# A change to a kernel

A Trainium2 kernel in Tile. Each change is traced through the code before it is run; then its result is given, and at the end why.

## The inputs

From the reference program:

~~~python
D_MODEL = 1024
BATCH = 1
SEQ = 1024
DEPTH = 1
D_MIX = D_MODEL
D_CONV = D_MIX // 2
CONV_GROUPS = 8
D_GLA = D_MIX - D_CONV
GLA_HEADS = 4
HEAD_V = D_GLA // GLA_HEADS
HEAD_K = HEAD_V // 2
D_GLA_K = GLA_HEADS * HEAD_K
GATE_RANK = 16
GATE_NORMALIZER = 16.0
CHUNK = 64
D_FF = 2816
CONV_WIDTH = 3
EPS = 1e-6
SPLIT_SIZES = (D_CONV, D_CONV, D_CONV,
               D_GLA_K, D_GLA_K, D_GLA, D_GLA,
               GATE_RANK, GATE_RANK)
D_IN = sum(SPLIT_SIZES)
N_MIXERS = 2
RMS_EPS = 1e-6
MLA_HEADS = 8
QK_NOPE_DIM = 128
QK_ROPE_DIM = 64
V_HEAD_DIM = 128
Q_LORA_RANK = 384
KV_LORA_RANK = 256
ROPE_THETA = 10000.0
Q_BLOCK = 128
MLA_WIDTH = MLA_HEADS * V_HEAD_DIM
MLA_QK_DIM = QK_NOPE_DIM + QK_ROPE_DIM
MLA_IN_WIDTH = Q_LORA_RANK + KV_LORA_RANK + QK_ROPE_DIM + MLA_WIDTH
HYENA_WIDTH = D_MODEL
HYENA_ORDER = 2
SHORT_CONV = 3
POS_EMB_DIM = 33
POS_BANDS = (POS_EMB_DIM - 1) // 2
FILTER_HIDDEN = 64
N_DIRS = 2
DECAY_TARGET = 1e-2
FAST_DECAY_PCT = 0.3
def setup_inputs(seed=0):
    out = dict(first_inputs(seed))
    for name, value in second_inputs(seed + 1).items():
        if name != "x":
            out[name + "_2"] = value
    return out
def setup_inputs(seed=0):
    import zlib
    import numpy as np
    out = dict(_drawn_inputs(seed))
    spreads = {}
    factors = {'gate_bias_fwd': 4.613,
     'gate_bias_bwd': 4.299,
     'l0_norm_2': 8.0,
     'l0_q_norm_2': 8.0,
     'l0_kv_norm_2': 8.0,
     'final_norm_2': 5.9}
    for name, (base, spread) in spreads.items():
        noise = np.random.default_rng([zlib.crc32(name.encode()), seed]).standard_normal(out[name].shape)
        drawn = base * np.exp(spread * noise) if base else spread * noise
        out[name] = jnp.asarray(drawn.astype(out[name].dtype))
    for name, factor in factors.items():
        out[name] = (out[name] * factor).astype(out[name].dtype)
    return out
~~~

## The kernel

This version passes the check below.

~~~python
import math
from contextlib import ExitStack
import concourse.bass as bass
import concourse.tile as tile
from concourse import mybir
from concourse.masks import make_identity
from concourse._compat import with_exitstack
F32 = mybir.dt.float32
F32R = mybir.dt.float32r
I32 = mybir.dt.int32
AF = mybir.ActivationFunctionType
ALU = mybir.AluOpType
AX = mybir.AxisListType
PSUM = bass.MemoryType.PSUM
DRAM = bass.MemoryType.DRAM
P = 128
L = 1024
D = 1024
NB = L // P
KT = D // P
D_CONV = 512
GLA_HEADS = 4
DK = 64
DV = 128
CHUNK = 64
NCH = L // CHUNK
D_FF = 2816
FF_T = D_FF // P
EPS = 1e-6
HEADS = 8
NOPE = 128
ROPE = 64
VD = 128
Q_RANK = 384
KV_RANK = 256
QT = Q_RANK // P
KVT = KV_RANK // P
SCALE = (NOPE + ROPE) ** -0.5
OFF_GB, OFF_GC, OFF_GV = 0, 512, 1024
OFF_Q, OFF_K, OFF_V, OFF_GO, OFF_LR = 1536, 1792, 2048, 2560, 3072
UNITS = ((0, 1, 2), (3, 4, 5), (6, 7))
class Block:
    def __init__(self, tc, a):
        self.tc, self.nc, self.a = tc, tc.nc, a
    def pool(self, ctx, name, bufs=1, **kw):
        return ctx.enter_context(self.tc.tile_pool(name=name, bufs=bufs, reuse_waits="tile", **kw))
    def psum(self, name="ps"):
        return self.ps.tile([P, 1024], F32, tag="ps", name=name)
    def bank(self, tag, name):
        return self.ps.tile([P, 512], F32, tag=tag, name=name)
    def split(self, src, hi, lo, scale=None):
        nc = self.nc
        if scale is None:
            nc.scalar.copy(hi, src)
            nc.vector.tensor_tensor(lo, src, hi.bitcast(F32), ALU.subtract)
        else:
            nc.scalar.activation(hi, src, AF.Copy, scale=scale)
            nc.vector.scalar_tensor_tensor(lo, src, scale, hi.bitcast(F32), ALU.mult, ALU.subtract)
    def mm3(self, out, lh, ll, rh, rl, start, stop):
        mm = self.nc.tensor.matmul
        mm(out, lh, rh, start=start, stop=False)
        mm(out, lh, rl, start=False, stop=False)
        mm(out, ll, rh, start=False, stop=stop)
    def rstd(self, ss, n, w=1):
        nc = self.nc
        ms = self.small.tile([P, 8], F32, tag="ms", name="ms")
        nc.vector.tensor_scalar(ms[:, :w], ss, 1.0 / n, EPS, ALU.mult, ALU.add)
        r = self.small.tile([P, 8], F32, tag="rstd", name="rstd")
        nc.gpsimd.tensor_tensor(r[:, :w], ms[:, :w], self.mhalf[:, :w], ALU.pow)
        return r
    def sumsq(self, src, junk):
        ss = self.small.tile([P, 1], F32, tag="ss", name="ss")
        self.nc.scalar.activation(junk, src, AF.Square, accum_out=ss)
        return ss
    def rows(self, *srcs):
        held = []
        def get():
            held.extend(self.row(s) for s in srcs if len(held) < len(srcs))
            return held
        return get
    def row(self, src, tag="grow", bufs=2):
        g = self.pp.tile([P, src.shape[-1]], F32, tag=tag, name="grow", bufs=bufs)
        self.nc.sync.dma_start(g, src.partition_broadcast(P))
        return g
    def weight(self, src, kt, m, view=None, pool=None):
        nc = self.nc
        v = lambda t: t[:, :kt * m].rearrange("p (k m) -> p k m", k=kt)
        raw = v(self.wp.tile([P, 1024], F32, tag="wr", name="wr"))
        if view is None:
            nc.sync.dma_start(raw, src.rearrange("(k p) m -> p k m", p=P))
        else:
            for k in range(kt):
                nc.sync.dma_start(view(raw[:, k]), src[k])
        pool, bufs = (pool, KT) if pool else (self.wp, 3)
        hi = v(pool.tile([P, 1024], F32R, tag="wh", name="wh", bufs=bufs))
        lo = v(pool.tile([P, 1024], F32R, tag="wl", name="wl", bufs=bufs))
        self.split(raw, hi, lo)
        return hi, lo
    def cm_half(self, ps, w, j, m=P):
        for k in range(KT):
            self.mm3(ps[:m], w[0][:, k], w[1][:, k], self.xh[j][:, k], self.xl[j][:, k], k == 0, k == KT - 1)
    def chan_major(self, src, m=P):
        w = self.weight(src, KT, m)
        ps = self.psum("ps_cm")
        for j in range(2):
            self.cm_half(ps[:, j * 512:(j + 1) * 512], w, j, m)
        return ps
    def norm(self, xb, g, hn):
        r = self.rstd(self.sumsq(xb, hn), D)
        self.nc.vector.scalar_tensor_tensor(hn, xb, r[:, :1], g, ALU.mult, ALU.mult)
    def to_x(self, hn, b):
        ps = self.psum("ps_t")
        for k in range(KT):
            self.nc.tensor.transpose(ps[:, k * P:(k + 1) * P], hn[:, k * P:(k + 1) * P], self.ident)
        s = slice((b % 4) * P, (b % 4 + 1) * P)
        self.split(ps.rearrange("p (k t) -> p k t", k=KT), self.xh[b // 4][:, :, s], self.xl[b // 4][:, :, s])
    def drain(self, n=None):
        while self.pending and n != 0:
            self.pending.pop(0)()
            n = None if n is None else n - 1
    def stream(self, ks, fetch, mult, post, name):
        seq = [(u, x) for u in range(len(UNITS)) for x in range(len(ks))]
        ahead = 2
        ops = {f: fetch(UNITS[f[0]], ks[f[1]]) for f in seq[:ahead]}
        at = 0
        for u, unit in enumerate(UNITS):
            x = 0
            while x < len(ks):
                n = ahead if x == 0 else 1
                for f in seq[at + ahead:at + ahead + n]:
                    if f not in ops:
                        ops[f] = fetch(UNITS[f[0]], ks[f[1]])
                if x == 0:
                    self.drain(len(UNITS[u - 1]) if u else 0)
                    ps = [self.psum(name) for _ in unit]
                for i in range(len(unit)):
                    for y in range(x, x + n):
                        mult(ps[i], ops[u, y], i, unit[i], y == 0, y == len(ks) - 1)
                x, at = x + n, at + n
                self.drain(1)
            self.drain()
            steps = [post(b, p_) for b, p_ in zip(unit, ps)]
            self.pending = [f for fs in zip(*steps) for f in fs]
    def outproj(self, act, w, order, post):
        def fetch(unit, k):
            n = len(unit) * P
            raw = self.sp.tile([P, 3 * P], F32, tag="ar", name="ar", bufs=3)[:, :n]
            self.nc.sync.dma_start(raw, act[k * P:(k + 1) * P, unit[0] * P:unit[0] * P + n])
            ah = self.pp.tile([P, 3 * P], F32R, tag="ah", name="ah", bufs=3)
            al = self.pp.tile([P, 3 * P], F32R, tag="al", name="al", bufs=3)
            self.split(raw, ah[:, :n], al[:, :n])
            return (ah, al) + tuple(t[:, 0] for t in w(k))
        def mult(ps, ops, i, b, first, last):
            ah, al, wh, wl = ops
            s = slice(i * P, (i + 1) * P)
            for j in range(2):
                c = slice(j * 512, (j + 1) * 512)
                self.mm3(ps[:, c], ah[:, s], al[:, s], wh[:, c], wl[:, c], first, last)
        self.stream(order, fetch, mult, post, "ps_o")
    def setup(self):
        nc, c, a = self.nc, self.const, self.a
        self.ident = c.tile([P, P], F32, name="ident")
        make_identity(nc, self.ident)
        self.identr = c.tile([P, P], F32R, name="identr")
        nc.vector.tensor_copy(self.identr, self.ident)
        self.mhalf = c.tile([P, 8], F32, name="mhalf")
        nc.vector.memset(self.mhalf, -0.5)
    def columns(self):
        nc, c, a = self.nc, self.const, self.a
        rows = self.pp.tile([P, 2, P], F32, tag="rows", name="rows")
        nc.vector.memset(rows, 0.0)
        nc.sync.dma_start(rows[:88, 0], a["conv_ffn"][0, 0:2].rearrange("w (t p) -> (w t) p", p=P))
        nc.sync.dma_start(rows[88:100, 0], a["conv_a"][0].rearrange("w (t p) -> (w t) p", p=P))
        nc.sync.dma_start(rows[100:104, 0, :DK], a["gate_bias_fwd"].rearrange("o (h p) -> (o h) p", p=DK))
        nc.sync.dma_start(rows[100:104, 0, DK:], a["gate_bias_bwd"].rearrange("o (h p) -> (o h) p", p=DK))
        nc.sync.dma_start(rows[104:105, 0], a["gla_head_norm"])
        nc.sync.dma_start(rows[:44, 1], a["conv_ffn"][0, 2:3].rearrange("w (t p) -> (w t) p", p=P))
        ps = self.psum("ps_cols")
        for i in range(2):
            nc.tensor.transpose(ps[:, i * P:(i + 1) * P], rows[:, i], self.ident)
        cols = c.tile([P, 2 * P], F32, name="cols")
        nc.vector.tensor_copy(cols, ps[:, :2 * P])
        cf = lambda w, t: cols[:, w * 44 + t:w * 44 + t + 1] if w < 2 else cols[:, P + t:P + t + 1]
        self.conv_ffn = cf
        self.conv_a = lambda w, t: cols[:, 88 + w * 4 + t:88 + w * 4 + t + 1]
        self.gate_bias = lambda h: cols[:, 100 + h:101 + h]
        self.head_norm = cols[:, 104:105]
    def mixer_in(self):
        nc, a = self.nc, self.a
        with ExitStack() as ctx:
            pp = self.pp = self.pool(ctx, "p0")
            self.ps = self.pool(ctx, "ps0", bufs=2, space=PSUM)
            xs, hs = {}, {}
            def load(b):
                xs[b] = pp.tile([P, D], F32, tag="xb", name="xb", bufs=4)
                nc.sync.dma_start(xs[b], a["x"][0, b * P:(b + 1) * P])
            def norm(b):
                hs[b] = pp.tile([P, D], F32, tag="hn", name="hn", bufs=2)
                self.norm(xs[b], g, hs[b])
            load(0)
            wv = pp.tile([P, KT, 512], F32, name="wv")
            wvh = pp.tile([P, KT, 512], F32R, name="wvh")
            wvl = pp.tile([P, KT, 512], F32R, name="wvl")
            src = a["w_in"][0].rearrange("(k p) c -> p k c", p=P)[:, :, OFF_V:OFF_V + 512]
            g = self.row(a["norm_mix_pre"][0], bufs=1)
            for k in range(0, KT, 2):
                nc.sync.dma_start(wv[:, k:k + 2], src[:, k:k + 2])
            load(1)
            norm(0)
            self.to_x(hs[0], 0)
            for k in range(KT):
                self.split(wv[:, k], wvh[:, k], wvl[:, k])
            for b in range(NB):
                if b + 2 < NB:
                    load(b + 2)
                if b + 1 < NB:
                    norm(b + 1)
                    self.to_x(hs[b + 1], b + 1)
                ps = self.bank("v", "ps_v")
                s = slice((b % 4) * P, (b % 4 + 1) * P)
                for k in range(KT):
                    self.mm3(ps, self.xh[b // 4][:, k, s], self.xl[b // 4][:, k, s], wvh[:, k], wvl[:, k], k == 0, k == KT - 1)
                nc.scalar.copy(self.vt[:, b], ps)
            self.columns()
    def mixer(self):
        nc, tc, a = self.nc, self.tc, self.a
        w_in = a["w_in"][0]
        vt = self.vt
        with ExitStack() as ctx:
            pp = self.pp = self.pool(ctx, "p1")
            self.ps = self.pool(ctx, "ps1", bufs=3, space=PSUM)
            def gbank(name):
                return self.ps.tile([P, 512], F32, tag="g", name=name, bufs=5)
            def halves(off, m=P):
                w = self.weight(w_in[:, off:off + m], KT, m)
                for j in range(2):
                    ps = self.bank("cm", "ps_cm")
                    self.cm_half(ps, w, j, m)
                    yield j, slice(j * 512, (j + 1) * 512), ps
            lr3 = pp.tile([96, L], F32R, tag="lr3", name="lr3")
            raw = self.wp.tile([P, 1024], F32, tag="wr", name="wr")[:, :KT * 32].rearrange("p (k m) -> p k m", k=KT)
            nc.sync.dma_start(raw, w_in[:, OFF_LR:OFF_LR + 32].rearrange("(k p) m -> p k m", p=P))
            whl = self.wp.tile([P, 1024], F32R, tag="wh", name="wh")[:, :KT * 64].rearrange("p (k m) -> p k m", k=KT)
            self.split(raw, whl[:, :, :32], whl[:, :, 32:])
            for j in range(2):
                c = slice(j * 512, (j + 1) * 512)
                ps = self.bank("cm", "ps_cm")
                for k in range(KT):
                    for x in (self.xh, self.xl):
                        nc.tensor.matmul(ps[:64], whl[:, k], x[j][:, k], start=x is self.xh and k == 0,
                                         stop=x is self.xl and k == KT - 1)
                lr = pp.tile([32, 512], F32, tag="sc", name="lr", bufs=2)
                nc.scalar.copy(lr, ps[32:64])
                nc.vector.tensor_tensor(lr, ps[:32], lr, ALU.add)
                nc.scalar.copy(lr3[0:32, c], lr)
                nc.vector.tensor_tensor(lr3[32:64, c], lr, lr3[0:32, c].bitcast(F32), ALU.subtract)
                nc.scalar.copy(lr3[64:96, c], lr)
            graw = pp.tile([32, 512], F32, tag="sc", name="graw", bufs=2)
            nc.vector.memset(graw, 0.0)
            gv = graw.rearrange("r (h e d) -> r h e d", h=GLA_HEADS, e=2)
            nc.sync.dma_start(gv[0:16, :, 0], a["gate_up_fwd"][0].rearrange("r (h d) -> r h d", h=GLA_HEADS))
            nc.sync.dma_start(gv[16:32, :, 1], a["gate_up_bwd"][0].rearrange("r (h d) -> r h d", h=GLA_HEADS))
            g3 = pp.tile([96, 512], F32R, tag="g3", name="g3")
            nc.scalar.copy(g3[0:32], graw)
            nc.scalar.copy(g3[32:64], graw)
            nc.vector.tensor_tensor(g3[64:96], graw, g3[0:32].bitcast(F32), ALU.subtract)
            masks = []
            for sgn, (r0, c0) in ((1, (0, 64)), (-1, (64, 0))):
                m = pp.tile([P, P], F32, tag="ones", name="maskf")
                nc.gpsimd.memset(m, 1.0)
                nc.gpsimd.affine_select(out=m, in_=m, pattern=[[sgn, P]], compare_op=ALU.is_ge,
                                        fill=0.0, base=0, channel_multiplier=-sgn)
                nc.vector.memset(m[r0:r0 + 64, c0:c0 + 64], 0.0)
                mi = pp.tile([P, P], I32, name=f"mask{sgn}")
                nc.vector.tensor_copy(mi, m)
                masks.append(mi)
            smask = pp.tile([P, NCH, CHUNK], F32, name="smask")
            nc.vector.memset(smask, 1.0)
            nc.vector.memset(smask[:64, :, 0:1], 0.0)
            nc.vector.memset(smask[64:, :, CHUNK - 1:CHUNK], 0.0)
            sm = smask.rearrange("p c i -> p (c i)")
            sz = []
            for i in range(2):
                t = pp.tile([P, 512], F32, name=f"sz{i}")
                nc.gpsimd.memset(t, 0.0)
                sz.append(t)
            dd = {}
            def evac(nm, t, off, func, scale=1.0):
                d = dd[nm, t] = self.dram.tile([P, L], F32, name=f"{nm}d{t}")
                for j, c, ps in halves(off + t * P):
                    ev = pp.tile([P, 512], F32, tag="ev", name="ev", bufs=2)
                    nc.scalar.activation(ev, ps, func, scale=scale)
                    nc.sync.dma_start(d[:, c], ev)
            def qk(t):
                evac("q", t, OFF_Q, AF.Copy, DK ** -0.5)
                evac("k", t, OFF_K, AF.Copy)
            def conv(t):
                gc = pp.tile([P, L], F32, tag="cv", name="cv")
                for j, c, ps in halves(OFF_GC + t * P):
                    nc.scalar.copy(gc[:, c], ps)
                for j, c, ps in halves(OFF_GV + t * P):
                    nc.vector.tensor_tensor(gc[:, c], ps, gc[:, c], ALU.mult)
                acc = pp.tile([P, L], F32, tag="ca", name="ca")
                nc.scalar.activation(acc, gc, AF.Copy, scale=self.conv_a(1, t))
                nc.vector.scalar_tensor_tensor(acc[:, 1:], gc[:, :-1], self.conv_a(0, t), acc[:, 1:], ALU.mult, ALU.add)
                nc.vector.scalar_tensor_tensor(acc[:, :-1], gc[:, 1:], self.conv_a(2, t), acc[:, :-1], ALU.mult, ALU.add)
                for j, c, ps in halves(OFF_GB + t * P):
                    ev = pp.tile([P, 512], F32, tag="ev", name="ev", bufs=2)
                    nc.vector.tensor_tensor(ev, ps, acc[:, c], ALU.mult)
                    nc.sync.dma_start(self.y1[t * P:(t + 1) * P, c], ev)
            c3 = lambda t: t.rearrange("p (c i) -> p c i", c=NCH)
            half = [slice(0, 512), slice(512, 1024)]
            def front(h):
                t1 = pp.tile([P, L], F32, tag="t1", name="t1")
                la = pp.tile([P, L], F32, tag="la", name="la")
                for c in half:
                    ps = gbank("ps_g")
                    nc.tensor.matmul(ps, g3[:, h * P:(h + 1) * P], lr3[:, c], start=True, stop=True)
                    nc.scalar.activation(t1[:, c], ps, AF.Abs, bias=self.gate_bias(h))
                    nc.vector.tensor_scalar(la[:, c], ps, self.gate_bias(h), 0.0, ALU.add, ALU.min)
                nc.scalar.activation(t1, t1, AF.Exp, scale=-1.0)
                nc.scalar.activation(t1, t1, AF.Ln, bias=1.0)
                nc.vector.tensor_tensor(la, la, t1, ALU.subtract)
                cum = pp.tile([P, L], F32, tag="t1", name="cum")
                nc.vector.tensor_tensor_scan(cum[:64], sm[:64], la[:64], 0.0, ALU.mult, ALU.add)
                nc.vector.tensor_tensor_scan(cum[64:, ::-1], sm[64:, ::-1], la[64:, ::-1], 0.0, ALU.mult, ALU.add)
                e1 = pp.tile([P, L], F32, tag="e1", name="e1", bufs=2)
                e2 = pp.tile([P, L], F32, tag="e2", name="e2")
                e3 = pp.tile([P, L], F32, tag="la", name="e3")
                dec = self.small.tile([P, NCH], F32, tag="dec", name="dec", bufs=2)
                cc = c3(cum)
                lf, lb = cc[:64, :, CHUNK - 1:CHUNK], cc[64:, :, 0:1]
                iv = 1.0 / 16.0
                nc.vector.tensor_tensor(c3(e3)[:64], lf.to_broadcast([64, NCH, CHUNK]), cc[:64], ALU.subtract)
                nc.vector.tensor_tensor(c3(e3)[64:], lb.to_broadcast([64, NCH, CHUNK]), cc[64:], ALU.subtract)
                nc.scalar.activation(e3, e3, AF.Exp, scale=iv)
                nc.scalar.activation(e2, cum, AF.Exp, scale=-iv)
                nc.scalar.activation(e1, cum, AF.Exp, scale=iv)
                nc.scalar.activation(dec[:64].rearrange("p (c o) -> p c o", o=1), lf, AF.Exp, scale=iv)
                nc.scalar.activation(dec[64:].rearrange("p (c o) -> p c o", o=1), lb, AF.Exp, scale=iv)
                qk2 = []
                r = slice((h % 2) * 64, (h % 2 + 1) * 64)
                for nm in ("q", "k"):
                    t = pp.tile([P, L], F32, tag=nm + "2", name=nm + "2")
                    nc.sync.dma_start(t[:64], dd[nm, h // 2][r])
                    nc.sync.dma_start(t[64:], dd[nm, h // 2][r])
                    qk2.append(t)
                q2, k2 = qk2
                nc.vector.tensor_tensor(e3, e3, k2, ALU.mult)
                nc.vector.tensor_tensor(e2, e2, k2, ALU.mult)
                nc.vector.tensor_tensor(e1, e1, q2, ALU.mult)
                return e1, e2, e3, dec
            def states(h, qin, kin, kout, dec):
                hv = slice(h * DV, (h + 1) * DV)
                kt = pp.tile([P, NB, P], F32, tag="kt", name="kt")
                kv = pp.tile([P, NCH, DV], F32, tag="kv", name="kv")
                kv4 = kv.rearrange("p (b e) d -> p b e d", e=2)
                for g in (0, 1):
                    ps = gbank("ps_kt")
                    for b in range(4):
                        nc.tensor.transpose(ps[:, b * P:(b + 1) * P], kout[:, (g * 4 + b) * P:(g * 4 + b + 1) * P], self.ident)
                    nc.scalar.copy(kt[:, g * 4:g * 4 + 4].rearrange("p b d -> p (b d)"), ps)
                sc = []
                for g in (0, 1):
                    for e in (0, 1):
                        ps = gbank("ps_kv")
                        r = slice(e * 64, (e + 1) * 64)
                        for b in range(4):
                            nc.tensor.matmul(ps[:, b * DV:(b + 1) * DV], kt[r, g * 4 + b], vt[r, g * 4 + b, hv], start=True, stop=True)
                        nc.scalar.copy(kv4[:, g * 4:g * 4 + 4, e], ps.rearrange("p (b d) -> p b d", b=4))
                    for e in (0, 1):
                        ps = gbank("ps_s")
                        r = slice(e * 64, e * 64 + 64)
                        for b in range(4):
                            s = slice((g * 4 + b) * P, (g * 4 + b + 1) * P)
                            nc.tensor.matmul(ps[:, b * P:(b + 1) * P], kin[r, s], qin[r, s], start=True, stop=True)
                        nc.vector.copy_predicated(sz[e].rearrange("p (b i) -> p b i", b=4),
                                                  masks[e].rearrange("p (o i) -> p o i", o=1).to_broadcast([P, 4, P]),
                                                  ps.rearrange("p (b i) -> p b i", b=4))
                    t = pp.tile([P, 512], F32, tag="sc", name="sc", bufs=2)
                    nc.vector.tensor_tensor(t, sz[0], sz[1], ALU.add)
                    sc.append(t)
                st = pp.tile([P, NCH, DV], F32, tag="st", name="st")
                nc.gpsimd.memset(st[:64, 0], 0.0)
                nc.gpsimd.memset(st[64:, NCH - 1], 0.0)
                for i in range(NCH - 1):
                    for lo, c, n in ((0, i, i + 1), (64, NCH - 1 - i, NCH - 2 - i)):
                        r = slice(lo, lo + 64)
                        nc.vector.scalar_tensor_tensor(st[r, n], st[r, c], dec[r, c:c + 1], kv[r, c], ALU.mult, ALU.add)
                return sc, st
            def outputs(h, qin, sc, st):
                hv = slice(h * DV, (h + 1) * DV)
                on = pp.tile([P, NB, DV], F32, tag="kt", name="on")
                for g in (0, 1):
                    po = gbank("ps_og")
                    for b in range(4):
                        nc.tensor.matmul(po[:, b * DV:(b + 1) * DV], sc[g][:, b * P:(b + 1) * P], vt[:, g * 4 + b, hv],
                                         start=b == 0, stop=False, skip_group_check=True)
                    for i in range(8):
                        r, c = slice((i % 2) * 64, (i % 2 + 1) * 64), g * 8 + i
                        nc.tensor.matmul(po[r, (i // 2) * DV:(i // 2 + 1) * DV], qin[:, c * CHUNK:(c + 1) * CHUNK], st[:, c],
                                         start=False, stop=True, skip_group_check=True)
                    o = on[:, g * 4:g * 4 + 4]
                    nc.scalar.activation(o.rearrange("p b d -> p (b d)"), po, AF.Square)
                    ss = self.small.tile([P, 4], F32, tag="ss8", name="ss8", bufs=2)
                    nc.vector.reduce_sum(ss, o, axis=AX.X)
                    r4 = self.rstd(ss, DV, 4)
                    nc.vector.tensor_tensor(o, po.rearrange("p (b d) -> p b d", b=4),
                                            r4[:, :4].rearrange("p (b o) -> p b o", o=1).to_broadcast([P, 4, DV]), ALU.mult)
                for g in (0, 1):
                    ps = gbank("ps_ot")
                    for b in range(4):
                        nc.tensor.transpose(ps[:, b * P:(b + 1) * P], on[:, g * 4 + b], self.ident)
                    c = half[g]
                    sg = pp.tile([P, 512], F32, tag="sg", name="sg", bufs=1)
                    nc.sync.dma_start(sg, dd["go", h][:, c])
                    nc.vector.scalar_tensor_tensor(sg, ps, self.head_norm, sg, ALU.mult, ALU.mult)
                    nc.sync.dma_start(self.y1[D_CONV + h * P:D_CONV + (h + 1) * P, c], sg)
            go = lambda t: evac("go", t, OFF_GO, AF.Silu)
            qk(0)
            f = front(0)
            qk(1)
            go(0)
            go(1)
            go(2)
            go(3)
            for h in range(GLA_HEADS):
                with tc.high_priority():
                    sc, st = states(h, *f)
                    qin = f[0]
                    if h + 1 < GLA_HEADS:
                        f = front(h + 1)
                    outputs(h, qin, sc, st)
                conv(h)
    def residual(self, b, ps, x_in, x_out, rows):
        nc = self.nc
        g_post, g_pre = rows()
        t = self.tp.tile([P, D], F32, tag="t", name="t", bufs=3)
        xr = self.pp.tile([P, D], F32, tag="xr", name="xr", bufs=3)
        def scale():
            nc.sync.dma_start(xr, x_in[b * P:(b + 1) * P])
            r = self.rstd(self.sumsq(ps, t), D)
            nc.vector.scalar_tensor_tensor(t, ps, r[:, :1], g_post, ALU.mult, ALU.mult)
        def add():
            nc.vector.tensor_tensor(xr, t, xr, ALU.add)
            nc.sync.dma_start(x_out[b * P:(b + 1) * P], xr)
            self.norm(xr, g_pre, t)
        return scale, add, lambda: self.to_x(t, b)
    def conv_mlp(self):
        nc, a = self.nc, self.a
        w_up = a["w_up"][0]
        for i in range(FF_T):
            tiles = (i, FF_T + i)
            ws, pss = [], []
            for t in tiles:
                ws.append(self.weight(w_up[:, t * P:(t + 1) * P], KT, P))
                if i:
                    pss.append(self.psum("ps_cm"))
                    for j in range(2):
                        self.cm_half(pss[-1][:, j * 512:(j + 1) * 512], ws[-1], j)
            if not i:
                self.drain(2)
                pss = [self.psum("ps_cm") for _ in tiles]
                for j in range(2):
                    for w, ps in zip(ws, pss):
                        self.cm_half(ps[:, j * 512:(j + 1) * 512], w, j)
                    self.drain()
            acc = []
            for t, ps in zip(tiles, pss):
                y = self.pp.tile([P, L], F32, tag="yc", name="yc", bufs=6)
                nc.scalar.activation(y, ps, AF.Copy, scale=self.conv_ffn(1, t))
                nc.vector.scalar_tensor_tensor(y[:, 1:], ps[:, :-1], self.conv_ffn(0, t), y[:, 1:], ALU.mult, ALU.add)
                nc.vector.scalar_tensor_tensor(y[:, :-1], ps[:, 1:], self.conv_ffn(2, t), y[:, :-1], ALU.mult, ALU.add)
                acc.append(y)
            nc.scalar.activation(acc[0], acc[0], AF.Silu)
            nc.vector.tensor_tensor(acc[1], acc[0], acc[1], ALU.mult)
            nc.sync.dma_start(self.gd[i * P:(i + 1) * P], acc[1])
    def rope(self, x1, x2, o1, o2, cos, sin, tmp):
        tt = self.nc.vector.tensor_tensor
        tt(o1, x1, cos, ALU.mult)
        tt(tmp, x2, sin, ALU.mult)
        tt(o1, o1, tmp, ALU.subtract)
        tt(o2, x1, sin, ALU.mult)
        tt(tmp, x2, cos, ALU.mult)
        tt(o2, o2, tmp, ALU.add)
    def mla_in(self):
        nc, a, pp = self.nc, self.a, self.pp
        w = a["l0_w_in_2"]
        gq = self.row(a["l0_q_norm_2"], tag="gq", bufs=1)
        gkv = self.row(a["l0_kv_norm_2"], tag="gkv", bufs=1)
        cos = pp.tile([P, NB, 32], F32, name="cos")
        sin = pp.tile([P, NB, 32], F32, name="sin")
        nc.sync.dma_start(cos, a["cos"].rearrange("(b p) f -> p b f", p=P))
        nc.sync.dma_start(sin, a["sin"].rearrange("(b p) f -> p b f", p=P))
        ch, cl = self.ch, self.cl
        W = Q_RANK + KV_RANK + ROPE
        NC = QT + KVT
        def post(b, p_):
            kv = p_[:, 512:512 + KV_RANK]
            pe = p_[:, 512 + KV_RANK:512 + KV_RANK + ROPE]
            cn = pp.tile([P, NC * P + P], F32, tag="cn", name="cn", bufs=3)
            def norms():
                r1 = self.rstd(self.sumsq(p_[:, :Q_RANK], cn[:, :Q_RANK]), Q_RANK)
                r2 = self.rstd(self.sumsq(kv, cn[:, Q_RANK:NC * P]), KV_RANK)
                ro = cn[:, NC * P:]
                tmp = pp.tile([P, 32], F32, tag="rt", name="rt", bufs=2)
                self.rope(pe[:, :32], pe[:, 32:], ro[:, :32], ro[:, 32:64], cos[:, b], sin[:, b], tmp)
                nc.vector.tensor_copy(ro[:, 64:], ro[:, :64])
                nc.vector.scalar_tensor_tensor(cn[:, :Q_RANK], p_[:, :Q_RANK], r1[:, :1], gq, ALU.mult, ALU.mult)
                nc.vector.scalar_tensor_tensor(cn[:, Q_RANK:NC * P], kv, r2[:, :1], gkv, ALU.mult, ALU.mult)
            def turn():
                pt = self.psum("ps_ct")
                for k in range(NC + 1):
                    nc.tensor.transpose(pt[:, k * P:(k + 1) * P], cn[:, k * P:(k + 1) * P], self.ident)
                bs = slice(b * P, (b + 1) * P)
                self.split(pt[:, :NC * P].rearrange("p (k t) -> p k t", k=NC), ch[:, :, bs], cl[:, :, bs])
                self.split(pt[:, NC * P:(NC + 1) * P], self.ka[:, bs], self.kb[:, bs])
            return norms, turn
        def mult(ps, ops, i, b, first, last):
            s = slice((b % 4) * P, (b % 4 + 1) * P)
            k, wh, wl = ops
            lh, ll = self.xh[b // 4][:, k, s], self.xl[b // 4][:, k, s]
            self.mm3(ps[:, :Q_RANK], lh, ll, wh[:, 0, :Q_RANK], wl[:, 0, :Q_RANK], first, last)
            self.mm3(ps[:, 512:512 + W - Q_RANK], lh, ll, wh[:, 0, Q_RANK:], wl[:, 0, Q_RANK:], first, last)
        self.stream(list(range(KT)), lambda unit, k: (k,) + self.weight(w[k * P:(k + 1) * P, :W], 1, W), mult, post, "ps_c")
        def gate(t):
            ps = self.chan_major(w[:, W + t * P:W + (t + 1) * P])
            ev = pp.tile([P, L], F32, tag="evg", name="evg", bufs=2)
            nc.scalar.activation(ev, ps, AF.Silu)
            nc.sync.dma_start(self.sgd[t], ev)
        uq = a["l0_w_uq_2"].rearrange("(k p) (h e) -> k p h e", p=P, h=HEADS)
        def q_pe(g, u):
            if u == 0:
                self.wpe = self.weight([uq[k, :, g * 4:g * 4 + 4, NOPE:] for k in range(QT)], QT, 256,
                                       lambda t: t.rearrange("p (h e) -> p h e", h=4))
            wh, wl = self.wpe
            ps = self.psum("ps_tk")
            for i in range(4):
                s = slice((u * 4 + i) * P, (u * 4 + i + 1) * P)
                for k in range(QT):
                    self.mm3(ps[:, i * 256:(i + 1) * 256], ch[:, k, s], cl[:, k, s], wh[:, k], wl[:, k], k == 0, k == QT - 1)
            x = ps.rearrange("p (b h e) -> p b h e", b=4, h=4)
            rp = pp.tile([P, 4, 4, ROPE], F32, tag="rp", name="rp")
            tmp = pp.tile([P, 4, 4, 32], F32, tag="rpt", name="rpt")
            bc = lambda t: t[:, u * 4:u * 4 + 4].rearrange("p b (o f) -> p b o f", o=1).to_broadcast([P, 4, 4, 32])
            self.rope(x[..., :32], x[..., 32:], rp[..., :32], rp[..., 32:], bc(cos), bc(sin), tmp)
            hl = pp.tile([P, 16, 2, ROPE], F32R, tag="hl", name="hl")
            self.split(rp.rearrange("p b h e -> p (b h) e"), hl[:, :, 0], hl[:, :, 1], SCALE)
            def turn(h2):
                pt = self.ps.tile([P, 1024], F32R, tag="ps", name="ps_pt")
                for h in range(2):
                    for i in range(4):
                        nc.tensor.transpose(pt[:, (h * 4 + i) * P:(h * 4 + i + 1) * P],
                                            hl[:, i * 4 + h2 * 2 + h].rearrange("p e d -> p (e d)"), self.identr)
                ev = pp.tile([P, 1024], F32, tag="evg", name="evp", bufs=2)
                nc.scalar.copy(ev, pt.bitcast(F32))
                for h in range(2):
                    nc.sync.dma_start(self.qpd[g * 4 + h2 * 2 + h][:, u * 512:(u + 1) * 512], ev[:, h * 512:(h + 1) * 512])
            return [lambda: turn(0), lambda: turn(1)]
        gate(0)
        self.drain(2)
        gate(1)
        self.drain()
        for i in range(4):
            self.pending = q_pe(i // 2, i % 2)
            gate(2 + i)
            self.drain()
        gate(6)
        gate(7)
    def attention(self):
        nc, pp, a = self.nc, self.pp, self.a
        heads, scores, units, vs = {}, {}, {}, {}
        wuq, wukv = a["l0_w_uq_2"], a["l0_w_ukv_2"]
        ukv = wukv.rearrange("(k p) (h e) -> k p h e", p=P, h=HEADS)
        ch, cl = self.ch, self.cl
        def prepare(h, alloc):
            q = [pp.tile([P, 2, 512], F32R, tag="q", name="q", bufs=3) for _ in range(2)]
            k = pp.tile([P, 2, L], F32R, tag="k", name="k", bufs=2)
            qp = pp.tile([P, L], F32R, tag="qp", name="qp", bufs=2)
            nc.gpsimd.dma_start(qp, self.qpd[h])
            if h % 2 == 0:
                for x in range(2):
                    vs[h + x] = pp.tile([P, 2, NB, VD], F32R, tag="v", name="v", bufs=3)
            heads[h] = q, k, qp, vs[h], [None, None]
            w = {}
            def proj(nm, src, k0, kn, j, scale, out):
                if j == 0:
                    w[nm] = self.weight(src, kn, P)
                ps = alloc()
                for x in range(kn):
                    c = slice(j * 512, (j + 1) * 512)
                    self.mm3(ps, w[nm][0][:, x], w[nm][1][:, x], ch[:, k0 + x, c], cl[:, k0 + x, c], x == 0, x == kn - 1)
                self.split(ps, out[:, 0], out[:, 1], scale)
            def values(u):
                if u == 0:
                    w["v"] = self.weight([ukv[x, :, h:h + 2, NOPE:] for x in range(KVT)], KVT, 256,
                                         lambda t: t.rearrange("p (h e) -> p h e", h=2))
                ps = alloc()
                for i in range(2):
                    s = slice((u * 2 + i) * P, (u * 2 + i + 1) * P)
                    for x in range(KVT):
                        self.mm3(ps[:, i * 256:(i + 1) * 256], ch[:, QT + x, s], cl[:, QT + x, s], w["v"][0][:, x], w["v"][1][:, x],
                                 x == 0, x == KVT - 1)
                p4 = ps.rearrange("p (b h e) -> p h b e", b=2, h=2)
                for x in range(2):
                    self.split(p4[:, x], vs[h + x][:, 0, u * 2:u * 2 + 2], vs[h + x][:, 1, u * 2:u * 2 + 2])
            wq = wuq[:, h * (NOPE + ROPE):h * (NOPE + ROPE) + NOPE]
            wk = wukv[:, h * (NOPE + VD):h * (NOPE + VD) + NOPE]
            kc = lambda j: k[:, :, j * 512:(j + 1) * 512]
            steps = [lambda: proj("k", wk, QT, KVT, 0, None, kc(0)), lambda: proj("k", wk, QT, KVT, 1, None, kc(1)),
                     lambda: proj("q", wq, 0, QT, 0, SCALE, q[0]), lambda: proj("q", wq, 0, QT, 1, SCALE, q[1])]
            if h % 2 == 0:
                steps += [lambda u=u: values(u) for u in range(4)]
            return steps
        def score(g):
            h, b = divmod(g, NB)
            q, k, qp = heads[h][:3]
            q, s, sl = q[b // 4], slice(b * P, (b + 1) * P), slice((b % 4) * P, (b % 4 + 1) * P)
            ps = self.psum("ps_s")
            for j in range(2):
                c = slice(j * 512, (j + 1) * 512)
                nc.tensor.matmul(ps[:, c], q[:, 0, sl], k[:, 0, c], start=True, stop=False)
                nc.tensor.matmul(ps[:, c], q[:, 0, sl], k[:, 1, c], start=False, stop=False)
                nc.tensor.matmul(ps[:, c], q[:, 1, sl], k[:, 0, c], start=False, stop=False)
                nc.tensor.matmul(ps[:, c], qp[:, s], self.ka[:, c], start=False, stop=False)
                nc.tensor.matmul(ps[:, c], qp[:, s], self.kb[:, c], start=False, stop=True)
            nm = self.small.tile([P, 1], F32, tag="nm", name="nm")
            nc.vector.reduce_max(nm, ps, axis=AX.X, negate=True)
            e = pp.tile([P, L], F32, tag="e", name="e", bufs=3)
            sm = self.small.tile([P, 1], F32, tag="sm", name="sm")
            nc.scalar.activation(e, ps, AF.Exp, bias=nm, accum_out=sm)
            rs = self.small.tile([P, 1], F32, tag="rs", name="rs")
            nc.vector.reciprocal(rs, sm)
            nc.gpsimd.tensor_scalar(e, e, rs, 1.0, ALU.mult, ALU.mult)
            scores[g] = e
        def probs(g):
            e = scores.pop(g)
            u, i = divmod(g, 2)
            if i == 0:
                units[u] = (pp.tile([P, NB, 256], F32R, tag="pth", name="pth", bufs=3),
                            pp.tile([P, NB, 256], F32R, tag="ptl", name="ptl", bufs=2))
            pt = self.psum("ps_pt")
            for kt in range(NB):
                nc.tensor.transpose(pt[:, kt * P:(kt + 1) * P], e[:, kt * P:(kt + 1) * P], self.ident)
            s = slice(i * P, (i + 1) * P)
            self.split(pt.rearrange("p (k t) -> p k t", k=NB), units[u][0][:, :, s], units[u][1][:, :, s])
        def values(u):
            h, w = divmod(u, 4)
            v, sg = heads[h][3:]
            j = w // 2
            c = slice(j * 512, (j + 1) * 512)
            if w % 2 == 0:
                heads[h, "po"] = self.ps.tile([P, 512], F32, tag="po", name="po", bufs=1)
                sg[j] = pp.tile([P, 512], F32, tag="sg", name="sg", bufs=2)
                nc.sync.dma_start(sg[j], self.sgd[h][:, c])
            po = heads[h, "po"]
            pth, ptl = units.pop(u)
            for kt in range(NB):
                self.mm3(po[:, (w % 2) * 256:(w % 2 + 1) * 256], v[:, 0, kt], v[:, 1, kt], pth[:, kt], ptl[:, kt],
                         kt == 0, kt == NB - 1)
            if w % 2:
                nc.vector.tensor_tensor(sg[j], po, sg[j], ALU.mult)
                nc.sync.dma_start(self.y2[h * P:(h + 1) * P, c], sg[j])
        def spread(h):
            st = prepare(h, lambda: self.ps.tile([P, 512], F32, tag="pj", name="ps_pj", bufs=1))
            k0, k1, q0, q1 = st[:4]
            v = st[4:] or [None] * 4
            return [k0, k1, q0, v[0], q1, v[1], v[2], v[3]]
        for f in prepare(0, lambda: self.psum("ps_pj")[:, :512]):
            f()
        n = HEADS * NB
        score(0)
        score(1)
        for g in range(n):
            h, b = divmod(g, NB)
            if b == 0:
                steps = spread(h + 1) if h + 1 < HEADS else [None] * NB
            if g + 2 < n:
                score(g + 2)
            probs(g)
            if g % 2 == 0 and g >= 2:
                values(g // 2 - 1)
            if steps[b]:
                steps[b]()
        values(n // 2 - 1)
    def final(self, b, ps, g):
        nc = self.nc
        def post():
            xr = self.pp.tile([P, D], F32, tag="xr", name="xr", bufs=3)
            nc.sync.dma_start(xr, self.x2[b * P:(b + 1) * P])
            nc.vector.tensor_tensor(xr, ps, xr, ALU.add)
            t = self.pp.tile([P, D], F32, tag="t", name="t", bufs=2)
            self.norm(xr, g, t)
            nc.sync.dma_start(self.a["out"][0, b * P:(b + 1) * P], t)
        return (post,)
    def run(self):
        a = self.a
        self.pending = []
        with ExitStack() as top:
            self.const = self.pool(top, "const")
            self.small = self.pool(top, "small", bufs=4)
            self.wp = self.pool(top, "wp", bufs=3)
            self.dram = top.enter_context(self.tc.tile_pool(name="dram", bufs=1, space=DRAM))
            dt = lambda shape, name: self.dram.tile(shape, F32, name=name)
            self.y1, self.y2 = dt([D, L], "y1"), dt([D, L], "y2")
            self.x1, self.x2 = dt([L, D], "x1"), dt([L, D], "x2")
            self.gd = dt([D_FF, L], "gd")
            self.sgd = [dt([P, L], f"sgd{h}") for h in range(HEADS)]
            self.qpd = [dt([P, L], f"qpd{h}") for h in range(HEADS)]
            self.setup()
            xs = ExitStack()
            xp = self.pool(xs, "xp", side="right")
            self.xh = [xp.tile([P, KT, 512], F32R, name=f"xh{j}") for j in range(2)]
            self.xl = [xp.tile([P, KT, 512], F32R, name=f"xl{j}") for j in range(2)]
            self.sp = self.pool(xs, "sp", side="right")
            with ExitStack() as s1:
                self.vt = self.pool(s1, "vt").tile([P, NB, 512], F32, name="vt")
                self.mixer_in()
                self.mixer()
            psa = ExitStack()
            self.ps = self.pool(psa, "psA", bufs=4, space=PSUM)
            self.tp = self.pool(xs, "tp", side="right")
            with ExitStack() as s1:
                self.pp = self.pool(s1, "p3")
                g12 = self.rows(a["norm_mix_post"][0], a["norm_ffn_pre"][0])
                self.outproj(self.y1, lambda k: self.weight(a["w_out"][0, k * P:(k + 1) * P], 1, D), [4, 5, 6, 7, 0, 1, 2, 3],
                             lambda b, ps: self.residual(b, ps, a["x"][0], self.x1, g12))
                self.drain(2)
                self.conv_mlp()
                g34 = self.rows(a["norm_ffn_post"][0], a["l0_norm_2"])
                self.outproj(self.gd, lambda k: self.weight(a["w_down"][0, k * P:(k + 1) * P], 1, D), list(range(FF_T)),
                             lambda b, ps: self.residual(b, ps, self.x1, self.x2, g34))
                self.drain(2)
                self.drain(2)
            with ExitStack() as s0:
                cp = self.pool(s0, "cp")
                self.ka = cp.tile([P, L], F32R, name="ka")
                self.kb = cp.tile([P, L], F32R, name="kb")
                self.ch = cp.tile([P, QT + KVT, L], F32R, name="ch")
                self.cl = cp.tile([P, QT + KVT, L], F32R, name="cl")
                with ExitStack() as s1:
                    self.pp = self.pool(s1, "p7")
                    self.mla_in()
                psa.close()
                xs.close()
                with ExitStack() as s1:
                    self.pp = self.pool(s1, "p8")
                    self.ps = self.pool(s1, "psB", bufs=3, space=PSUM)
                    self.attention()
            with ExitStack() as s1:
                self.sp = self.pool(s1, "sp9")
                self.pp = self.pool(s1, "p9")
                self.ps = self.pool(s1, "psC", bufs=4, space=PSUM)
                gf = self.rows(a["final_norm_2"])
                wo = {}
                def w_out(k):
                    if k not in wo:
                        wo[k] = self.weight(a["l0_w_out_2"][k * P:(k + 1) * P], 1, D, pool=self.pp)
                    return wo[k]
                self.outproj(self.y2, w_out, list(range(KT)), lambda b, ps: self.final(b, ps, gf()[0]))
                self.drain()
def block_kernel(tc, *args):
    Block(tc, dict(zip(_INS + ["cos", "sin", "out"], args))).run()
_INS = ["x", "norm_mix_pre", "norm_mix_post", "norm_ffn_pre", "norm_ffn_post", "w_in", "conv_a", "gate_up_fwd",
        "gate_bias_fwd", "gate_up_bwd", "gate_bias_bwd", "gla_head_norm", "w_out", "w_up", "conv_ffn", "w_down",
        "l0_norm_2", "l0_w_in_2", "l0_q_norm_2", "l0_w_uq_2", "l0_kv_norm_2", "l0_w_ukv_2", "l0_w_out_2", "final_norm_2"]
_OUTS = [((1, 1024, 1024), "float32")]
def kernel(**inputs):
    import numpy as _np
    import concourse.bacc as _bacc
    import concourse.tile as _tile
    from concourse import mybir as _mybir
    from concourse.bass_utils import run_bass_kernel_spmd as _run
    nc = _bacc.Bacc("TRN2", target_bir_lowering=False, num_devices=1)
    arrays, args = {}, []
    def given(name, a):
        arrays[name] = a
        args.append(nc.dram_tensor(name, a.shape, _mybir.dt.from_np(a.dtype), kind="ExternalInput").ap())
    for name in _INS:
        given(f"in_{name}_dram", _np.ascontiguousarray(inputs[name]))
    inv = 1.0 / (_np.float32(10000.0) ** (_np.arange(0, ROPE, 2, dtype=_np.float32) / _np.float32(ROPE)))
    ang = (_np.arange(L, dtype=_np.float32)[:, None] * inv[None, :].astype(_np.float32)).astype(_np.float32)
    given("cos_dram", _np.cos(ang).astype(_np.float32))
    given("sin_dram", _np.sin(ang).astype(_np.float32))
    for i, (shape, dtype) in enumerate(_OUTS):
        dt = _mybir.dt.from_np(_np.dtype(dtype))
        args.append(nc.dram_tensor(f"out_{i}_dram", shape, dt, kind="ExternalOutput").ap())
    with _tile.TileContext(nc) as tc:
        block_kernel(tc, *args)
    r = _run(nc, [arrays], core_ids=[0])
    got = tuple(r.results[0][f"out_{i}_dram"] for i in range(len(_OUTS)))
    return got[0]
~~~

## The check

Each version is built for the chip and then run in the instruction-level simulator with its race detector on. The run must end, and the outputs must be finite and agree with the reference within bounds. A version can fail by a data race, a semaphore race, a deadlock, NaN or inf, wrong values, a read of memory that it has not written, or a refusal by the build. The simulator fills memory that was never written with NaN and refuses most reads of bytes that still belong to an earlier tile. Tile gives a tile its slot at its first write; tiles of one tag take their slots in the order in which the code first writes them, while other ready work may be reordered; a deadlock over slots is found when the kernel is built.

## Change 1, to the kernel above

~~~diff
--- before.py
+++ after.py
@@ -264,26 +264,21 @@
             nc.scalar.copy(g3[0:32], graw)
             nc.scalar.copy(g3[32:64], graw)
             nc.vector.tensor_tensor(g3[64:96], graw, g3[0:32].bitcast(F32), ALU.subtract)
-            masks = []
-            for sgn, (r0, c0) in ((1, (0, 64)), (-1, (64, 0))):
-                m = pp.tile([P, P], F32, tag="ones", name="maskf")
-                nc.gpsimd.memset(m, 1.0)
-                nc.gpsimd.affine_select(out=m, in_=m, pattern=[[sgn, P]], compare_op=ALU.is_ge,
-                                        fill=0.0, base=0, channel_multiplier=-sgn)
-                nc.vector.memset(m[r0:r0 + 64, c0:c0 + 64], 0.0)
-                mi = pp.tile([P, P], I32, name=f"mask{sgn}")
-                nc.vector.tensor_copy(mi, m)
-                masks.append(mi)
+            ones = pp.tile([P, 2, CHUNK], F32, name="ones")
+            nc.gpsimd.memset(ones, 1.0)
+            for e, sgn in enumerate((1, -1)):
+                for r in (slice(0, 64), slice(64, P)):
+                    nc.gpsimd.affine_select(out=ones[r, e], in_=ones[r, e], pattern=[[sgn, CHUNK]], compare_op=ALU.is_ge,
+                                            fill=0.0, base=0, channel_multiplier=-sgn)
+            mask = pp.tile([P, 2, CHUNK], I32, name="mask")
+            nc.vector.tensor_copy(mask, ones)
             smask = pp.tile([P, NCH, CHUNK], F32, name="smask")
             nc.vector.memset(smask, 1.0)
             nc.vector.memset(smask[:64, :, 0:1], 0.0)
             nc.vector.memset(smask[64:, :, CHUNK - 1:CHUNK], 0.0)
             sm = smask.rearrange("p c i -> p (c i)")
-            sz = []
-            for i in range(2):
-                t = pp.tile([P, 512], F32, name=f"sz{i}")
-                nc.gpsimd.memset(t, 0.0)
-                sz.append(t)
+            sz = pp.tile([P, 2, 4, CHUNK], F32, name="sz")
+            nc.gpsimd.memset(sz, 0.0)
             dd = {}
             def evac(nm, t, off, func, scale=1.0):
                 d = dd[nm, t] = self.dram.tile([P, L], F32, name=f"{nm}d{t}")
@@ -362,23 +357,22 @@
                     nc.scalar.copy(kt[:, g * 4:g * 4 + 4].rearrange("p b d -> p (b d)"), ps)
                 sc = []
                 for g in (0, 1):
+                    pkv = [gbank("ps_kv") for _ in range(2)]
+                    for b in range(4):
+                        for e in (0, 1):
+                            r = slice(e * 64, (e + 1) * 64)
+                            nc.tensor.matmul(pkv[e][:, b * DV:(b + 1) * DV], kt[r, g * 4 + b], vt[r, g * 4 + b, hv], start=True, stop=True)
                     for e in (0, 1):
-                        ps = gbank("ps_kv")
+                        nc.scalar.copy(kv4[:, g * 4:g * 4 + 4, e], pkv[e].rearrange("p (b d) -> p b d", b=4))
+                    for e in (0, 1):
+                        ps = gbank("ps_s")[:, :4 * CHUNK].rearrange("p (b i) -> p b i", b=4)
                         r = slice(e * 64, (e + 1) * 64)
-                        for b in range(4):
-                            nc.tensor.matmul(ps[:, b * DV:(b + 1) * DV], kt[r, g * 4 + b], vt[r, g * 4 + b, hv], start=True, stop=True)
-                        nc.scalar.copy(kv4[:, g * 4:g * 4 + 4, e], ps.rearrange("p (b d) -> p b d", b=4))
-                    for e in (0, 1):
-                        ps = gbank("ps_s")
-                        r = slice(e * 64, e * 64 + 64)
-                        for b in range(4):
-                            s = slice((g * 4 + b) * P, (g * 4 + b + 1) * P)
-                            nc.tensor.matmul(ps[:, b * P:(b + 1) * P], kin[r, s], qin[r, s], start=True, stop=True)
-                        nc.vector.copy_predicated(sz[e].rearrange("p (b i) -> p b i", b=4),
-                                                  masks[e].rearrange("p (o i) -> p o i", o=1).to_broadcast([P, 4, P]),
-                                                  ps.rearrange("p (b i) -> p b i", b=4))
-                    t = pp.tile([P, 512], F32, tag="sc", name="sc", bufs=2)
-                    nc.vector.tensor_tensor(t, sz[0], sz[1], ALU.add)
+                        for c in range(8):
+                            s = slice((g * 8 + c) * CHUNK, (g * 8 + c + 1) * CHUNK)
+                            nc.tensor.matmul(ps[(c % 2) * 64:(c % 2 + 1) * 64, c // 2], kin[r, s], qin[r, s], start=True, stop=True)
+                        nc.vector.copy_predicated(sz[:, e], mask[:, e:e + 1].to_broadcast([P, 4, CHUNK]), ps)
+                    t = pp.tile([P, 4, CHUNK], F32, tag="sc", name="sc", bufs=2)
+                    nc.vector.tensor_tensor(t, sz[:, 0], sz[:, 1], ALU.add)
                     sc.append(t)
                 st = pp.tile([P, NCH, DV], F32, tag="st", name="st")
                 nc.gpsimd.memset(st[:64, 0], 0.0)
@@ -393,9 +387,10 @@
                 on = pp.tile([P, NB, DV], F32, tag="kt", name="on")
                 for g in (0, 1):
                     po = gbank("ps_og")
-                    for b in range(4):
-                        nc.tensor.matmul(po[:, b * DV:(b + 1) * DV], sc[g][:, b * P:(b + 1) * P], vt[:, g * 4 + b, hv],
-                                         start=b == 0, stop=False, skip_group_check=True)
+                    for i in range(8):
+                        r = slice((i % 2) * 64, (i % 2 + 1) * 64)
+                        nc.tensor.matmul(po[r, (i // 2) * DV:(i // 2 + 1) * DV], sc[g][r, i // 2], vt[r, g * 4 + i // 2, hv],
+                                         start=i < 2, stop=False, skip_group_check=True)
                     for i in range(8):
                         r, c = slice((i % 2) * 64, (i % 2 + 1) * 64), g * 8 + i
                         nc.tensor.matmul(po[r, (i // 2) * DV:(i // 2 + 1) * DV], qin[:, c * CHUNK:(c + 1) * CHUNK], st[:, c],
~~~

### Trace

1. The hunks, in order.
- Hunk 1a: `masks` (two [128,128] I32) becomes `ones` [128,2,64] F32 and `mask` [128,2,64] I32, with four `affine_select` calls on partition halves.
- Hunk 1b: `sz` becomes one tile [128,2,4,64], zeroed once.
- Hunk 2a: two `pkv` tiles of PSUM tag "g" (bufs=5) are opened together, and their matmuls alternate in `e`.
- Hunk 2b: scores become eight 64×64 matmuls per `e` into `ps` [128,4,64]; `sc` (tag "sc", bufs=2) becomes [128,4,64].
- Hunk 3: the first loop into `po` becomes eight K=64, M=64 matmuls with `start=i < 2`.

2. Masks. The mask for chunk c must be triangular in the key index inside the chunk against the column 0..63. For `r = slice(0, 64)`, `sgn = 1`: value = column − channel ≥ 0, the same as the old upper left block. For `r = slice(64, P)`, with `base=0`: is the channel counted from the operand's first partition or from partition 0? Counted from the operand's start, both halves get the right triangle. Counted absolutely, column − (64..127) is always negative, so the forward mask is all 0 and the backward mask all 1 on odd chunks, which gives wrong values. The Trainium skill does not say which holds for `affine_select`, so this stays open. The memset before the selects and the copy after them are ordinary tile accesses, for which Tile places the semaphores. GpSimd touches only SBUF here.

3. `sz`. `nc.gpsimd.memset(sz, 0.0)` writes all 512 elements per partition before the first `copy_predicated`. The mask is fixed per `e`, so masked-out positions stay 0 over all heads, and selected positions are rewritten each trip. Nothing stale is summed.

4. `pkv`. For b=0: e=0 reads `kt[0:64, 0]` and writes `pkv[0][:, 0:128]`; e=1 reads `kt[64:128, 0]` and writes `pkv[1][:, 0:128]`. The last trip, g=1, b=3, uses block 7 and columns 384:512. The two row tiles alternate but write two live tiles, hence two banks. Each matmul has `start=True, stop=True`, so cleared bits cost nothing. Slots: two of five are held until the two `nc.scalar.copy` calls, which need only `kv`, the same tile as before. No slot cycle arises.

5. Score matmuls. For g=0, e=0, c=0: `s = 0:64`, `kin[0:64, s]` is K=64, M=64, and the output is `ps[0:64, 0]`. c=1 gives `ps[64:128, 0]`, c=4 gives `ps[0:64, 2]`, c=7 gives `ps[64:128, 3]`. For g=1, c=7, `s = 960:1024`, in range. All eight share one row tile (`r` is fixed per `e`) and differ only in column tile. The Trainium skill, "PSUM — Partial Sum Buffer", states that different column tiles may use one bank at once on disjoint partitions. The eight writes cover all of [128,4,64], so `copy_predicated` reads nothing unwritten, and it has a single PSUM input. The two values of `e` take separate `gbank` tiles.

6. Tag "sc" is sized to its largest tile, `lr` and `graw` at 2 KiB per partition; the new `sc` is 1 KiB. SBUF use falls overall, as `sz` and the masks shrink.

7. Values into `po`. For i=0: lhsT `sc[g][0:64, 0]` (keys by queries of chunk 8g), rhs `vt[0:64, 4g, hv]`, output `po[0:64, 0:128]`. For i=1: partitions 64:128 on all three. Key partitions match the token partitions of `vt`, since chunk 8g+i lies in block 4g + i//2, half i%2. The arithmetic matches the old block-diagonal product.

8. Written-bits. i=0 with start clears the bank's bits on quadrants 0 and 1 and sets columns 0:128. i=1 does the same on quadrants 2 and 3, leaving quadrants 0 and 1 alone. i=2..7 have no start, find clear bits at columns 128:512 and overwrite. The second loop, `start=False`, adds on `po[r, (i // 2) * DV:...]`, where every bit is set. The accumulation is right.

9. Row tiles in the `po` bank. `po` is one [128,512] F32 tile, one bank. The Trainium skill, "TensorE: Matmul & The Clock Gate", takes the row position from the start partition of lhsT and rhs, and the column position from the output's start partition. Even i runs at tile (0,0), odd i at (64,64). So consecutive matmuls from different row tiles write the same bank, and matmuls in different row groups run concurrently. Does anything separate them? Both are TensorE instructions on disjoint regions of `po`; Tile gives two TensorE instructions queue order only, which is not enough across row tiles of one tiling mode that write one bank and quadrant. `skip_group_check=True` is named for accumulation groups and no printed line shows it adding a wait. The old loop used the full 128 rows for every write into `po`, so this pairing is new.

10. Do disjoint quadrants excuse it? Even i writes quadrants 0 and 1, odd i quadrants 2 and 3. The PSUM page cited in step 5 measured the collision for two row tiles on one bank and quadrant, but the vendor rule it quotes says that different row tiles cannot access the same bank at the same time and leaves the synchronisation to software, with no exception by quadrant. The disjoint-partition allowance is given for column tiles only. The safe form under Tile is a PSUM tile per row tile, which `pkv` and `ps_s` follow and `po` does not. The pair i=0, i=1 at h=0, g=0 is the first to break it, on every schedule. The step from i=7 to the second loop is less clear: `po[0:64, 0:128]` there overlaps i=0, not i=7.

11. Weighing. Steps 3 to 8 close. The channel origin in step 2 is open and would show only at the final comparison as wrong values. The unsynchronised alternation of row tiles into the single `po` bank is certain to be issued and comes earlier, in `outputs(0, ...)`. If the detector judged by bank and quadrant the version could pass, and the builder might instead refuse it. The forecast is a PSUM bank conflict reported as a data race.

Verdict before the run: it fails with a data race (chance of passing: 40 in 100).

### Result

The version passed the check.

## Why change 1 passed

A near version failed with a data race:

~~~text
PsumBankConflict: PSUM bank conflict (core 0): PE WRITE(ps_s_1178) and the earlier PE WRITE(ps_s_1178) both use PSUM bank 7, partitions 0-31, and nothing orders them: the earlier instruction is PE instruction #473 and engine PE is only synchronized with PE instructions through #453. PSUM collision: two Tensor Engine matmuls from different row tiles (stationary operands at SBUF partitions 0 and 64, tiling mode 64x64) write the same PSUM bank quadrant (partitions 0-63 and 0-63) without ordering. The PE array runs different row tiles of one tiling mode concurrently; on trn2 this is NRT error 1004 (PSUM_COLLISION) at 4 or more fp32 columns per matmul and silently wrong sums at 1-2 columns.
[cut]
~~~

From that version to this one:

~~~diff
--- before.py
+++ after.py
@@ -365,11 +365,11 @@
                     for e in (0, 1):
                         nc.scalar.copy(kv4[:, g * 4:g * 4 + 4, e], pkv[e].rearrange("p (b d) -> p b d", b=4))
-                    ps = gbank("ps_s").rearrange("p (e b i) -> p e b i", e=2, b=4)
                     for e in (0, 1):
+                        ps = gbank("ps_s")[:, :4 * CHUNK].rearrange("p (b i) -> p b i", b=4)
                         r = slice(e * 64, (e + 1) * 64)
                         for c in range(8):
                             s = slice((g * 8 + c) * CHUNK, (g * 8 + c + 1) * CHUNK)
-                            nc.tensor.matmul(ps[(c % 2) * 64:(c % 2 + 1) * 64, e, c // 2], kin[r, s], qin[r, s], start=True, stop=True)
-                    nc.vector.copy_predicated(sz, mask.rearrange("p e (o i) -> p e o i", o=1).to_broadcast([P, 2, 4, CHUNK]), ps)
+                            nc.tensor.matmul(ps[(c % 2) * 64:(c % 2 + 1) * 64, c // 2], kin[r, s], qin[r, s], start=True, stop=True)
+                        nc.vector.copy_predicated(sz[:, e], mask[:, e:e + 1].to_broadcast([P, 4, CHUNK]), ps)
                     t = pp.tile([P, 4, CHUNK], F32, tag="sc", name="sc", bufs=2)
                     nc.vector.tensor_tensor(t, sz[:, 0], sz[:, 1], ALU.add)
~~~

The checker's rule, from the message and from the measurement on the PSUM page cited in step 5: two matmuls from different row tiles of one tiling mode collide when they write the same bank and the same 32-partition quadrant unordered.

The near version had one `gbank("ps_s")` outside the `e` loop. With `r` at 0:64 and then 64:128, both row tiles wrote `ps[0:64, e, c // 2]` for even c: columns 0:256 and 256:512 of one bank, same quadrants. That matches "stationary operands at SBUF partitions 0 and 64" and "partitions 0-63 and 0-63". The pair is likely c=0 of e=1 against an even c of e=0. The passing version has the same matmuls, but `ps = gbank("ps_s")[:, :4 * CHUNK]` stands inside `for e in (0, 1)`, so each row tile has its own PSUM tile. `pkv` is split likewise.

In `po` the row tiles share a bank, but one `r` slices `po[r, ...]`, `sc[g][r, i // 2]` and `vt[r, ...]`. In the first loop, row tile 0 writes only quadrants 0 and 1, row tile 64 only quadrants 2 and 3.

The vendor sentence on that page forbids different row tiles in one bank without naming quadrants, which is wider than the message. The `po` loop on a chip is not run.

The trace in hindsight. Step 10 went wrong. It had the deciding fact, "Even i writes quadrants 0 and 1, odd i quadrants 2 and 3", and the measurement per bank and quadrant, then let the vendor sentence, "with no exception by quadrant", decide. It assumed that the detector judges by whole bank. The shared `r` in `po[r, ...]` and `sc[g][r, i // 2]` showed that no quadrant is written by both 64-row tiles, so "the first to break it, on every schedule" is false for this check, and the forecast in step 11 falls with it; that step's reservation, that a detector judging by bank and quadrant could pass the version, agrees with the result.

Step 10's doubt about the second loop also did not materialise: `qin[:, ...]` uses all 128 rows, another tiling mode than 64x64.

Step 2's open question produced no wrong values, so the simulator likely counts the `affine_select` channel from the operand's first partition; the chip is not run. Step 5 closed the real risk correctly, and the counts in steps 3 to 8 hold.

To carry over. When a change makes matmuls from different row tiles of one tiling mode write one PSUM tile, list the output quadrants per row tile: a shared bank and quadrant, unordered, conflicts even at disjoint columns, while disjoint quadrants passed this check. A PSUM tile per row tile removes the question.
